# A change to a kernel

A Trainium2 kernel in Tile. Each change is traced through the code before it is run; then its result is given, and at the end why.

## The reference

~~~python
import math
import jax, jax.numpy as jnp
from jax import lax
import numpy as np
D_MODEL = 2048
BATCH = 1
SEQ = 512
DEPTH = 1
N_META = 16
BLOCK_Q = 128
SB_HEADS = 8
SB_HEAD_DIM = 128
SB_WIDTH = SB_HEADS * SB_HEAD_DIM
DIFF_HEADS = 8
DIFF_QK_DIM = 64
DIFF_V_DIM = 2 * DIFF_QK_DIM
DIFF_QK_WIDTH = DIFF_HEADS * 2 * DIFF_QK_DIM
DIFF_WIDTH = DIFF_HEADS * DIFF_V_DIM
MIX_WIDTH = SB_WIDTH + DIFF_WIDTH
IN_SIZES = (SB_WIDTH, SB_WIDTH, SB_WIDTH, SB_WIDTH,
            DIFF_QK_WIDTH, DIFF_QK_WIDTH, DIFF_WIDTH, DIFF_WIDTH)
IN_WIDTH = 4 * SB_WIDTH + 2 * DIFF_QK_WIDTH + 2 * DIFF_WIDTH
ROPE_THETA = 500000.0
ROT_DIM = DIFF_QK_DIM // 4
RMS_EPS = 1e-6
SUBLN_EPS = 1e-5
kernel_name = "hybrid_stickbreak_diffattn_layer"
def rms_norm(x, w, eps=RMS_EPS):
    xf = x.astype(jnp.float32)
    y = xf * lax.rsqrt(jnp.mean(xf * xf, axis=-1, keepdims=True) + eps)
    return (y * w.astype(jnp.float32)).astype(x.dtype)
def lambda_init_for(layer):
    return 0.8 - 0.6 * math.exp(-0.3 * layer)
def partial_rope(x, cos, sin):
    half = ROT_DIM // 2
    c = cos[None, :, None, None, :]
    s = sin[None, :, None, None, :]
    x1 = x[..., :half]
    x2 = x[..., half:ROT_DIM]
    return jnp.concatenate([x1 * c - x2 * s, x2 * c + x1 * s, x[..., ROT_DIM:]], axis=-1)
def stick_breaking_block(q, k, v, q_pos, k_pos):
    z = jnp.einsum('bhqd,bhkd->bhqk', q, k) / math.sqrt(q.shape[-1])
    mask = k_pos[None, :] < q_pos[:, None]
    log_beta = jax.nn.log_sigmoid(z)
    log_keep = jnp.where(mask, jax.nn.log_sigmoid(-z), 0.0)
    tail = lax.cumsum(log_keep, axis=3, reverse=True) - log_keep
    a = jnp.where(mask, jnp.exp(log_beta + tail), 0.0)
    return jnp.einsum('bhqk,bhkd->bhqd', a, v)
def diff_attention_block(q, k, v, lam, q_pos, k_pos):
    s = jnp.einsum('bhcqd,bhckd->bhcqk', q, k) / math.sqrt(q.shape[-1])
    mask = k_pos[None, :] <= q_pos[:, None]
    p = jax.nn.softmax(jnp.where(mask, s, -jnp.inf), axis=-1)
    w = p[:, :, 0] - lam * p[:, :, 1]
    return jnp.einsum('bhqk,bhkd->bhqd', w, v)
def setup_inputs(seed: int = 0) -> dict:
    key = jax.random.key(seed)
    ks = jax.random.split(key, 13)
    f32 = jnp.float32
    x = jax.random.normal(ks[0], (BATCH, SEQ, D_MODEL), f32)
    meta = jax.random.normal(ks[1], (N_META, D_MODEL), f32)
    norm_w = 1.0 + 0.02 * jax.random.normal(ks[2], (DEPTH, D_MODEL), f32)
    w_in = jax.random.normal(ks[3], (DEPTH, D_MODEL, IN_WIDTH), f32) * D_MODEL ** -0.5
    q_norm_w = 1.0 + 0.02 * jax.random.normal(ks[4], (DEPTH, DIFF_QK_DIM), f32)
    k_norm_w = 1.0 + 0.02 * jax.random.normal(ks[5], (DEPTH, DIFF_QK_DIM), f32)
    lambda_q1 = 0.1 * jax.random.normal(ks[6], (DEPTH, DIFF_QK_DIM), f32)
    lambda_k1 = 0.1 * jax.random.normal(ks[7], (DEPTH, DIFF_QK_DIM), f32)
    lambda_q2 = 0.1 * jax.random.normal(ks[8], (DEPTH, DIFF_QK_DIM), f32)
    lambda_k2 = 0.1 * jax.random.normal(ks[9], (DEPTH, DIFF_QK_DIM), f32)
    subln_w = 1.0 + 0.02 * jax.random.normal(ks[10], (DEPTH, DIFF_V_DIM), f32)
    w_out = jax.random.normal(ks[11], (DEPTH, MIX_WIDTH, D_MODEL), f32) * MIX_WIDTH ** -0.5
    return {"x": x, "meta": meta, "norm_w": norm_w, "w_in": w_in,
            "q_norm_w": q_norm_w, "k_norm_w": k_norm_w,
            "lambda_q1": lambda_q1, "lambda_k1": lambda_k1,
            "lambda_q2": lambda_q2, "lambda_k2": lambda_k2,
            "subln_w": subln_w, "w_out": w_out}
def reference(x, meta, norm_w, w_in, q_norm_w, k_norm_w, lambda_q1, lambda_k1,
              lambda_q2, lambda_k2, subln_w, w_out):
    f32 = jnp.float32
    b, seq = x.shape[0], x.shape[1]
    h = jnp.concatenate(
        [jnp.broadcast_to(meta[None].astype(x.dtype), (b, N_META, D_MODEL)), x], axis=1)
    t_all = h.shape[1]
    pos = jnp.arange(t_all, dtype=f32)
    inv_freq = ROPE_THETA ** (-jnp.arange(0, ROT_DIM, 2, dtype=f32) / ROT_DIM)
    ang = pos[:, None] * inv_freq[None, :]
    cos, sin = jnp.cos(ang), jnp.sin(ang)
    split_at = list(np.cumsum(IN_SIZES)[:-1])
    real_blocks = [(N_META + i * BLOCK_Q, N_META + (i + 1) * BLOCK_Q)
                   for i in range(seq // BLOCK_Q)]
    for l in range(DEPTH):
        last = l == DEPTH - 1
        q_start = N_META if last else 0
        blocks = ([] if last else [(0, N_META)]) + real_blocks
        lam_init = lambda_init_for(l)
        u = rms_norm(h, norm_w[l])
        proj = jnp.einsum('btd,de->bte', u, w_in[l])
        sb_q, sb_k, sb_v, sb_g, df_q, df_k, df_v, df_g = jnp.split(proj, split_at, axis=-1)
        def heads(t, n, d):
            return t.reshape(b, t.shape[1], n, d).transpose(0, 2, 1, 3).astype(f32)
        sbq = heads(sb_q[:, q_start:], SB_HEADS, SB_HEAD_DIM)
        sbk = heads(sb_k, SB_HEADS, SB_HEAD_DIM)
        sbv = heads(sb_v, SB_HEADS, SB_HEAD_DIM)
        dq = df_q.reshape(b, t_all, DIFF_HEADS, 2, DIFF_QK_DIM).astype(f32)
        dk = df_k.reshape(b, t_all, DIFF_HEADS, 2, DIFF_QK_DIM).astype(f32)
        dq = partial_rope(rms_norm(dq, q_norm_w[l]), cos, sin).transpose(0, 2, 3, 1, 4)
        dk = partial_rope(rms_norm(dk, k_norm_w[l]), cos, sin).transpose(0, 2, 3, 1, 4)
        dq = dq[:, :, :, q_start:]
        dv = heads(df_v, DIFF_HEADS, DIFF_V_DIM)
        lam = (jnp.exp(jnp.sum(lambda_q1[l].astype(f32) * lambda_k1[l].astype(f32)))
               - jnp.exp(jnp.sum(lambda_q2[l].astype(f32) * lambda_k2[l].astype(f32)))
               + lam_init)
        sb_outs, df_outs = [], []
        for (a, e) in blocks:
            q_pos = jnp.arange(a, e)
            k_pos = jnp.arange(e)
            qa, qe = a - q_start, e - q_start
            sb_outs.append(stick_breaking_block(
                sbq[:, :, qa:qe], sbk[:, :, :e], sbv[:, :, :e], q_pos, k_pos))
            df_outs.append(diff_attention_block(
                dq[:, :, :, qa:qe], dk[:, :, :, :e], dv[:, :, :e], lam, q_pos, k_pos))
        t_q = t_all - q_start
        sb_o = jnp.concatenate(sb_outs, axis=2).transpose(0, 2, 1, 3).reshape(b, t_q, SB_WIDTH)
        df_o = jnp.concatenate(df_outs, axis=2).transpose(0, 2, 1, 3)
        df_o = (rms_norm(df_o, subln_w[l], SUBLN_EPS) * (1.0 - lam_init)).reshape(b, t_q, DIFF_WIDTH)
        mixed = jnp.concatenate(
            [sb_o * jax.nn.silu(sb_g[:, q_start:].astype(f32)),
             df_o * jax.nn.silu(df_g[:, q_start:].astype(f32))], axis=-1).astype(h.dtype)
        y = jnp.einsum('bte,ed->btd', mixed, w_out[l])
        h = jnp.concatenate([h[:, :q_start], h[:, q_start:] + y], axis=1)
    return h[:, N_META:]
_drawn_inputs = setup_inputs
def setup_inputs(seed=0):
    import zlib
    import numpy as np
    out = dict(_drawn_inputs(seed))
    spreads = {}
    factors = {'norm_w': 3.761,
     'q_norm_w': 8.0,
     'k_norm_w': 8.0,
     'lambda_q1': 6.971,
     'lambda_k2': 8.0,
     'subln_w': 22.897}
    for name, (base, spread) in spreads.items():
        noise = np.random.default_rng([zlib.crc32(name.encode()), seed]).standard_normal(out[name].shape)
        drawn = base * np.exp(spread * noise) if base else spread * noise
        out[name] = __import__('jax').numpy.asarray(drawn.astype(out[name].dtype))
    for name, factor in factors.items():
        out[name] = (out[name] * factor).astype(out[name].dtype)
    return out
~~~

## The kernel

This version passes the check below. Parts that the changes do not touch are left out, as marked.

~~~python
import math
from contextlib import ExitStack
import numpy as np
import concourse.bacc as bacc
import concourse.bass as bass
import concourse.tile as tile
from concourse import mybir
from concourse.bass_utils import run_bass_kernel_spmd
F32 = mybir.dt.float32
F32R = mybir.dt.float32r
BF16 = mybir.dt.bfloat16
AF = mybir.ActivationFunctionType
ALU = mybir.AluOpType
AX = mybir.AxisListType
P = 128
META = 16
SEQ = 512
T = META + SEQ
QH = SEQ // 2
MH = META // 2
TH = QH + MH
KT = 16
NH = 8
NB = SEQ // P
NKB = 5
H = KT // 2
HO = H - 1
PACE = 0.23
NP = KT - 2 * HO
EPS = 1e-6
SUB_EPS = 1e-5
NEG = -1.0e30
SB_SCALE = 1.0 / math.sqrt(128.0)
DF_SCALE = 1.0 / 8.0
LAM_INIT = 0.8 - 0.6 * math.exp(-0.3 * 0)
C_ID, C_MSB, C_MDF, C_BLK, C_ONE = 0, 128, 256, 384, 512
C_COS = 640
C_SIN = C_COS + T
C_COL = C_SIN + T
C_N = C_COL + 8
M_NW, M_QW, M_KW, M_SW, M_LAM = 0, 16, 17, 18, 19
M_N = 19 + 256
SHUF = [(j + 8) if j < 8 else (j - 8) if j < 16 else j for j in range(32)]
B11, B21, B22, T1, T3, T4, T2 = range(7)
STEPS = (("a", "a11", B11), ("d", "s1", T1), ("a", "s2", T2), ("g", "s3", T3),
         ("b", "a12", B21), ("c", "a22", T4), ("e", "s4", B22))
def pairs():
    o = []
    for h in range(NH - 1):
        o += [("d_kv", h, 40 + h, 48 + h), ("d_qg", h, 32 + h, 56 + h)]
        o += [("s_kv", h, 8 + h, 16 + h), ("s_qg", h, h, 24 + h)]
    h = NH - 1
    o += [("d_kv", h, 40 + h, 48 + h), ("qq", h, 32 + h, h), ("s_kv", h, 8 + h, 16 + h), ("gg", h, 56 + h, 24 + h)]
    return o
def out_pairs():
    return [("o", 2 * i, 2 * i, 2 * i + 1) for i in range(8)]
def mix_order():
    return [e for h in range(NH) for e in (8 + h, h)]
def build(nc, tc, ctx, hT, win, wout, wpl, xT, prm, cst, out):
    V, S, G, PE = nc.vector, nc.scalar, nc.gpsimd, nc.tensor
    hp = tc.high_priority
    cp = ctx.enter_context(tc.tile_pool(name="cp", bufs=1))
    up = ctx.enter_context(tc.tile_pool(name="up", bufs=1))
    wp = ctx.enter_context(tc.tile_pool(name="wp", bufs=1))
    ap_ = ctx.enter_context(tc.tile_pool(name="ap", bufs=1))
    ww = ctx.enter_context(tc.tile_pool(name="ww", bufs=1))
    sp = ctx.enter_context(tc.tile_pool(name="sp", bufs=1))
    pp = ctx.enter_context(tc.tile_pool(name="pp", bufs=2, space=bass.MemoryType.PSUM))
    dp = ctx.enter_context(tc.tile_pool(name="dp", bufs=1, space=bass.MemoryType.DRAM))
    def ps_at(name):
        return pp.tile([P, 1024], F32, tag="at", name=name)
    def ps_pj(name):
        return pp.tile([P, 512], F32, tag="pj", name=name, bufs=4)
    def st_tile(name):
        return ww.tile([P, T], F32, tag="st", name=name, bufs=5)
    def w1_tile(name, dt=F32):
        return ww.tile([P, T], dt, tag="w1", name=name, bufs=2)
    def w3_tile(name, dt=F32):
        return ww.tile([P, T], dt, tag="w3", name=name, bufs=1)
    def sh_tile(name):
        return ww.tile([P, T], F32, tag="sh", name=name)
    half = lambda t: t.rearrange("p (c n) -> p c n", c=2)
    def place(t, c, q):
        return [(t[:, META + c * QH:META + (c + 1) * QH], slice(0, QH))] + (
            [] if q else [(t[:, c * MH:(c + 1) * MH], slice(QH, TH))])
    half_ps = lambda t: t.rearrange("p (c n) -> p c n", c=2)[:, :, :TH]
    def split(hi, lo, src, E=V):
        S.activation(hi, src, AF.Copy)
        E.tensor_tensor(lo, src, hi.bitcast(F32), op=ALU.subtract)
    nc.scalar.preload_act_table_set("natural_log_exp_and_others")
    pr = cp.tile([P, M_LAM], F32, name="pr")
    nc.scalar.dma_start(pr, prm[:, :M_LAM])
    plan = pairs() + out_pairs()
    last_in = len(pairs()) - 1
    raw = {}
    wops = {}
    QUADS = ("a11", "a21", "a22", "a12")
    def depth(s):
        return H if s <= last_in else HO
    def units(s):
        return slice(0, 4), slice(4, depth(s))
    def w_load(s, which):
        o = s - last_in - 1
        if which == "pl":
            t = (cos_t, sin_t)[s % 2][:, :2 * NP * P].rearrange("p (k n) -> p k n", n=P)
            nc.sync.dma_start(t, wpl[o])
        else:
            t = wp.tile([P, H, P], F32, tag="wr", name=f"wr{s}{which}", bufs=4)[:, :depth(s)]
            nc.sync.dma_start(t, (win[s] if o < 0 else wout[o])[QUADS.index(which)])
        raw[s, which] = t
    def w_loads(s):
        for which in () if s == len(plan) else QUADS if s <= last_in else (*QUADS, "pl"):
            w_load(s, which)
    def w_split(src, nm, spare=None):
        n = src.shape[1]
        if spare:
            hi, lo = (pool.tile([P, 4, P], F32R, tag=tag, name=nm + tag)[:, :n] for pool, tag in spare)
        else:
            hi = wp.tile([P, 4, P], F32R, tag="wh", name=nm + "_h", bufs=4)[:, :n]
            lo = wp.tile([P, 4, P], F32R, tag="wl", name=nm + "_l", bufs=4)[:, :n]
        split(hi, lo, src)
        return hi, lo
    SUMS = {"s1": ("a21", "a21", "a22", ALU.add), "s2": ("a11", "a21", "a11", ALU.subtract),
            "s3": ("a21", "a22", "a11", ALU.subtract), "s4": ("a12", "a12", "a11", ALU.subtract)}
    def w_sum(s, which, u):
        if which in SUMS:
            o, x, y, op = SUMS[which]
            E = {"s1": G, "s2": G, "s4": G, "s3": G}[which] if s == 0 else G
            with hp(offset=600):
                E.tensor_tensor(raw[s, o][:, u], raw[s, x][:, u], raw[s, y][:, u], op=op)
    def w_prep(s, which, u=None, summed=False, spare=None):
        for v in units(s) if u is None else (units(s)[u],):
            if which == "pl":
                v = slice(0, 2 * NP)
            elif not summed:
                w_sum(s, which, v)
            src = raw[s, SUMS[which][0] if which in SUMS else which]
            with hp(offset=600):
                wops.setdefault((s, which), []).append((v, *w_split(src[:, v], f"w{s}{which}{v.start}", spare)))
            if which == "pl":
                break
    def preps():
        for s in range(1, len(plan)):
            while (s, "a11") not in raw:
                yield
            for which in ("a11", "s1", "s2", "s3", "a12", "pl", "a22", "s4"):
                if which != "pl" or s > last_in:
                    w_prep(s, which)
                    yield
    ahead = preps()
    ut = [tuple(up.tile([P, 7, TH], F32R, name=f"ut{x}{k}") for x in "hl") for k in range(H)]
    us = [tuple(t.rearrange("p a n -> p (a n)")[:, k * T:(k + 1) * T] for t in ut[HO]) for k in range(NP)]
    def operands(k, x, y, n, E, L=V):
        hl = [t[:, :, :n] for t in ut[k]]
        xs, ys = half(x), half(y)
        split(*(t[:, B11] for t in hl), xs[:, 0])
        split(*(t[:, B21:B22 + 1] for t in hl), ys)
        for o, p, q in ((xs[:, 0], xs[:, 1], xs[:, 0]), (xs[:, 1], ys[:, 1], xs[:, 1]),
                        (ys[:, 1], ys[:, 1], xs[:, 0]), (ys[:, 0], ys[:, 0], ys[:, 1])):
            E.tensor_tensor(o, p, q, op=ALU.subtract)
        split(*(t[:, T1:T3 + 1] for t in hl), xs)
        split(*(t[:, T4:T2 + 1] for t in hl), ys, L)
    nw = lambda k: pr[:, M_NW + k:M_NW + k + 1]
    ones_in = cp.tile([P, P], F32, name="ident")
    V.memset(ones_in, 1.0 / 2048.0)
    cos_t = cp.tile([P, T], F32, name="cos_t")
    sin_t = cp.tile([P, T], F32, name="sin_t")
    rstd = cp.tile([P, T], F32, name="rstd")
    ps = ps_at("ps_ms")
    msv = half_ps(ps)
    hts = []
    for pool, tag, n in ((ww, "st", 5), (ww, "w1", 2), (ww, "w3", 1), (ww, "sh", 1), (sp, "vh", 1), (sp, "vl", 1)):
        hts += [pool.tile([P, T], F32, tag=tag, name=f"h_{tag}{j}", bufs=n) for j in range(n)]
    for pool, tag in ((sp, "sdk"), (ap_, "a")):
        t = pool.tile([P, 3, T], F32, tag=tag, name="h_" + tag)
# ... lines 176 to 178 left out
    ht = dict(zip(order_h, hts))
    def h_load(k):
        nc.sync.dma_start(ht[k], hT[k])
    for j, k in enumerate(order_h):
        h_load(k)
        if j in (3, 5, 6, 7):
            w_load(0, QUADS[(3, 5, 6, 7).index(j)])
    for j, k in enumerate(order_h):
        t = (cos_t, sin_t, rstd)[j % 3]
        if j in ():
            G.tensor_tensor(t, ht[k], ht[k], op=ALU.mult)
        else:
            S.activation(t, ht[k], AF.Square)
        for c in range(2):
            PE.matmul(msv[:, c], ones_in, t[:, c * TH:(c + 1) * TH], start=(j == 0), stop=(j == KT - 1))
        V.tensor_scalar(ht[k], ht[k], nw(k), None, op0=ALU.mult)
        if k >= H:
            operands(k - H, ht[k - H], ht[k], TH, (V, G, G, G, G, G, G, G)[k - H], (V, V, V, V, V, V, V, V)[k - H])
        if k - H == 1:
            for which in ("a11", "s1", "s2", "s3", "a12", "a22", "s4"):
                if which == "s2":
                    w_sum(0, "s2", units(0)[0])
                else:
                    w_prep(0, which, 0, False, spare.get(which))
    ident = ones_in
    nc.sync.dma_start(ident, cst[:, C_ID:C_ID + P])
    cols = cp.tile([P, 8], F32, name="cols")
    nc.sync.dma_start(cols, cst[:, C_COL:C_COL + 8])
    nc.sync.dma_start(cos_t, cst[:, C_COS:C_COS + T])
    nc.sync.dma_start(sin_t, cst[:, C_SIN:C_SIN + T])
    blk64, e0, one128 = cols[:, 0:2], cols[:, 2:3], cols[:, 4:6]
    stage = st_tile("stage")[:, :512]
    nc.sync.dma_start(stage, cst[:, P:640])
    idb = cp.tile([P, P], BF16, name="idb")
    V.tensor_copy(idb, ident)
    msb = cp.tile([P, P], BF16, name="msb")
    V.tensor_copy(msb, stage[:, C_MSB - P:C_MSB])
    mdf = cp.tile([P, P], BF16, name="mdf")
    V.tensor_copy(mdf, stage[:, C_MDF - P:C_MDF])
    ones = cp.tile([P, 8], F32, name="ones")
    one = [ones[:, j:j + 1] for j in range(4)].pop
    ones_t = one()
    V.memset(ones_t, 1.0)
    mhalf = cp.tile([P, 2 * NKB], F32, name="mhalf")
    V.memset(mhalf, -0.5)
    t = w1_tile("rin_t")
    ms = w3_tile("rin_ms")
    for c in range(2):
        for dst, sl in place(ms, c, False):
            V.tensor_scalar(dst, msv[:, c, sl], EPS, None, op0=ALU.add)
    S.activation(t, ms, AF.Ln)
    S.activation(rstd, t, AF.Exp, scale=-0.5)
    G.tensor_tensor(t, rstd, rstd, op=ALU.mult)
    V.tensor_tensor(t, ms, t, op=ALU.mult)
    V.tensor_scalar(t, t, -0.5, 1.5, op0=ALU.mult, op1=ALU.add)
    V.tensor_tensor(rstd, rstd, t, op=ALU.mult)
    rq = cp.tile([P, 4], F32, name="rq")
    rqs = cp.tile([P, 4], F32, name="rqs")
    nrqs = cp.tile([P, 4], F32, name="nrqs")
    rq2 = cp.tile([P, 4], F32, name="rq2")
    rk = cp.tile([P, NKB], F32, name="rk")
    rk2 = cp.tile([P, NKB], F32, name="rk2")
    V.memset(rk, 1.0)
    ps = ps_at("ps_rq")
    for i in range(NB):
        PE.matmul(ps[:, i:i + 1], rstd[:, META + P * i:META + P * (i + 1)], e0, start=True, stop=True)
    for i in range(NKB):
        m = min(P, T - P * i)
        PE.matmul(ps[:m, 4 + i:5 + i], rstd[:, P * i:P * i + m], e0, start=True, stop=True)
    V.tensor_copy(rq, ps[:, 0:4])
    V.tensor_copy(rk[:, 0:4], ps[:, 4:8])
    V.tensor_copy(rk[:META, 4:5], ps[:META, 8:9])
    V.tensor_scalar(rqs, rq, SB_SCALE, None, op0=ALU.mult)
    V.tensor_scalar(nrqs, rq, -SB_SCALE, None, op0=ALU.mult)
    V.tensor_tensor(rq2, rq, rq, op=ALU.mult)
    V.tensor_tensor(rk2, rk, rk, op=ALU.mult)
    nlam = one()
    lt = st_tile("lt")
    nc.sync.dma_start(lt[:, 128:384], prm[:, M_LAM:])
    lv = lt[:, 128:384].rearrange("p (a b d) -> p a b d", a=2, b=2)
    lt = lt[:, :128].rearrange("p (a d) -> p a d", a=2)
    ld = ones[:, 4:6]
    le = ones[:, 6:8]
    V.tensor_tensor(lt, lv[:, :, 0, :], lv[:, :, 1, :], op=ALU.mult)
    V.tensor_reduce(ld, lt, axis=AX.X, op=ALU.add)
    S.activation(le, ld, AF.Exp)
    V.tensor_tensor(nlam, le[:, 1:2], le[:, 0:1], op=ALU.subtract)
    V.tensor_scalar(nlam, nlam, -LAM_INIT, None, op0=ALU.add)
    qw8 = one()
    V.tensor_scalar(qw8, pr[:, M_QW:M_QW + 1], DF_SCALE, None, op0=ALU.mult)
    kw = pr[:, M_KW:M_KW + 1]
    sw8 = one()
    V.tensor_scalar(sw8, pr[:, M_SW:M_SW + 1], 1.0 - LAM_INIT, None, op0=ALU.mult)
    def mm(o, w, u, start, stop, more=False):
        PE.matmul(o, w[0], u[0], start=start, stop=False, skip_group_check=more)
        PE.matmul(o, w[0], u[1], start=False, stop=False, skip_group_check=more)
        PE.matmul(o, w[1], u[0], start=False, stop=stop, skip_group_check=more)
    def product(o, ws, b, start=True, stop=True, more=False, u=None):
        depth = ws[1][0].stop if len(ws) > 1 else 0
        m = o.shape[1]
        for v, *w in ws if u is None else (ws[u],):
            for k in range(v.start, v.stop):
                mm(o, [x[:, k - v.start] for x in w], [x[:, b, :m] for x in ut[k]],
                   start and k == 0, stop and k == depth - 1, more)
                yield
    def plain(o, e, c, ws, more):
        m = o.shape[1]
        for k in range(NP):
            mm(o, [x[:, e * NP + k] for x in ws[0][1:]], [x[:, c * TH:c * TH + m] for x in us[k]],
               False, more or k == NP - 1, more)
            yield
    def proj_pair(s, dst, base=None, wait=None):
        n = TH if plan[s][0].endswith("kv") else QH
        banks = {}
        def bank(x):
            if x not in banks:
                if s == 0 and x in "ec":
                    t = ps_at("pj0")
                    banks["e"], banks["c"] = t[:, :n], t[:, 512:512 + n]
                else:
                    banks[x] = ps_pj(f"pj{s}{x}")[:, :n]
            return banks[x]
        def copied(x):
            t = wp.tile([P, TH], F32, tag="ev", name=f"ev{s}_{x}", bufs=4)[:, :n]
            with hp(offset=600):
                S.activation(t, bank(x), AF.Copy)
            return t
        def add(x, y):
            with hp(offset=600):
                G.tensor_tensor(x, x, y, op=ALU.add)
        def final(x, e, c, y):
            if (s, "pl") in wops:
                yield from plain(bank(x), e, c, wops[s, "pl"], x == "g")
            if base:
                y = base(e, c)
            with hp(offset=600):
                for d, sl in dst(e, c):
                    V.tensor_tensor(d, bank(x)[:, sl], y[:, sl], op=ALU.add)
        if s == 0:
            for x, which, b in STEPS:
                if which != "s2":
                    yield from product(bank(x), wops[s, which], b, True, False, False, 0)
        elif s != last_in:
            w_loads(s + 1)
        for x, which, b in STEPS:
            more = which == "s2"
            if s == 0:
                if more:
                    w_prep(s, which, 0, True)
                w_prep(s, which, 1)
            whole = s > 0 or more
            yield from product(bank(x), wops[s, which], b, whole and not more, x in "agd" or s <= last_in, more, None if whole else 1)
            next(ahead, None)
            if which == "a11":
                m1 = copied(x)
                if base:
                    add(base(0, 0), m1)
            elif which == "s1":
                m5 = copied(x)
            elif which == "s3":
                m7 = copied(x)
                add(m7, u2)
                if base:
                    add(base(1, 0), m7)
            elif which == "s2":
                u2 = copied(x)
                add(m5, u2)
                if base:
                    add(base(0, 1), m5)
                    add(base(1, 1), m5)
            elif wait is None:
                yield from final(x, *{"b": (0, 0, m1), "e": (0, 1, m5), "c": (1, 0, m7)}[x])
            if s == 0 and which == "s3":
                w_loads(1)
        if wait:
            yield from wait()
            for x, e, c, y in (("b", 0, 0, m1), ("e", 0, 1, m5), ("c", 1, 0, m7)):
                yield from final(x, e, c, y)
        yield from final("g", 1, 1, m5)
        next(ahead, None)
    at_off = [0, 256, 640, 1152]
    a_all = ap_.tile([P, 1152 + T], F32, tag="a", name="a_all")
    G.memset(a_all, 0.0)
    a_t = [a_all[:, at_off[i]:at_off[i] + min(P * (i + 2), T)] for i in range(NB)]
    def v_tiles(raw_v, nm):
        G.tensor_tensor(raw_v, raw_v, rstd, op=ALU.mult)
        pt = ps_at(nm + "_pt")
        for b in range(NKB):
            m = min(P, T - b * P)
            PE.transpose(pt[:m, b * P:(b + 1) * P], raw_v[:, b * P:b * P + m], ident)
        vh = sp.tile([P, NKB, P], F32R, tag="vh", name=nm + "_vh")
        vl = sp.tile([P, NKB, P], F32R, tag="vl", name=nm + "_vl")
        pv = pt[:, :NKB * P].rearrange("p (b n) -> p b n", b=NKB)
        split(vh[:, :4], vl[:, :4], pv[:, :4])
        split(vh[:META, 4], vl[:META, 4], pv[:META, 4])
        return vh, vl
    def gate(g, nm, w_tile):
        gf = g[:, META:]
        G.tensor_tensor(gf, gf, rstd[:, META:], op=ALU.mult)
        sg = w_tile(nm + "_sg")[:, :SEQ]
        S.activation(sg, gf, AF.Sigmoid)
        G.tensor_tensor(gf, gf, sg, op=ALU.mult)
        return gf
    def s_views(ps, i):
        n = META + P * (i + 1)
        if n <= 512:
            return n, ps[:, :n], [(ps[:, :max(n, 256)], slice(0, max(n, 256)))], ps[:, n - P:n]
        v = half_ps(ps)
        return n, v, [(v[:, c], slice(c * TH, (c + 1) * TH)) for c in range(2)], v[:, 1, TH - P:]
    def sview(t, i):
        return t if i < 3 else half(t)
    def pv_product(vh, vl, nm, res, gate, tail, last=False):
# ... lines 391 to 394 left out
        def turned(b):
# ... lines 396 to 404 left out
            h, l = (ap_.tile([P, SEQ - starts[b % 2]], F32R, tag=f"at{x}{b % 2}",
# ... lines 406 to 433 left out
    mixed_d = [dp.tile([P, SEQ], F32, tag=f"mix{e}", name=f"mixd{e}") for e in range(16)]
    order = mix_order()
    projected = []
    def mixed(e, gs):
        if e in order[-2:]:
            hi, lo = us[order.index(e) - 2 * HO]
            split(half(hi)[:, :, :QH], half(lo)[:, :, :QH], half(gs))
        else:
            nc.sync.dma_start(mixed_d[e], gs)
    def sb_keys(hd, rk_, kst):
        nm = f"sb{hd}"
        yield 0.5
        G.tensor_tensor(rk_, rk_, rstd, op=ALU.mult)
        sk = sp.tile([P, 2, T], F32R, tag="sdk", name=nm + "_sk")
        split(sk[:, 0], sk[:, 1], rk_)
        kst.append(sk)
    def sb_head(hd, kst, rv, rq_, rg):
        nm = f"sb{hd}"
        sk = kst[0]
        kh, kl = sk[:, 0], sk[:, 1]
        qh, ql = (sp.tile([P, SEQ], F32R, tag=f"dq{j}", name=f"{nm}_q{j}") for j in range(2))
# ... lines 455 to 481 left out
        V.tensor_tensor(gs, po, gs, op=ALU.mult)
        mixed(hd, gs)
        yield 1
    lo_half, hi_half = slice(0, 64), slice(64, 128)
    halves = (lo_half, hi_half)
    def rope(x, ts, nm):
        n = ts.stop - ts.start
        sh = sh_tile(nm + "_sh")[:, :n]
        V.stream_shuffle(sh, x, SHUF)
        G.tensor_tensor(sh, sh, sin_t[:, ts], op=ALU.mult)
        G.tensor_tensor(x, x, cos_t[:, ts], op=ALU.mult)
        V.tensor_tensor(x, x, sh, op=ALU.add)
    def small(nb, nm):
        return sp.tile([P, nb, 2], F32, tag="sm", name=nm, bufs=4)
    def rows_rsqrt(ms, nb, scale, scale2, eps, nm):
        bc = [P, nb, 2]
        m, r = small(nb, nm + "_m"), small(nb, nm + "_r")
        if scale2 is None:
            V.tensor_scalar(m, ms, eps, None, op0=ALU.add)
        else:
            V.tensor_tensor(m, ms, scale2.unsqueeze(2).to_broadcast(bc), op=ALU.mult)
            V.tensor_scalar(m, m, eps, None, op0=ALU.add)
        G.tensor_tensor(r, m, mhalf[:, :2 * nb].rearrange("p (a c) -> p a c", c=2), op=ALU.pow)
        if scale is not None:
            V.tensor_tensor(r, r, scale.unsqueeze(2).to_broadcast(bc), op=ALU.mult)
        return r
    def diff_q(hd, q, qst):
        nm = f"df{hd}"
        qf = q[:, META:]
        qsq = w1_tile(nm + "_qsq")[:, :SEQ]
        S.activation(qsq, qf, AF.Square)
        S.activation(qf, qf, AF.Copy, scale=qw8)
        yield 1.5
        pm = ps_at(nm + "_qm")
        for i in range(NB):
            PE.matmul(pm[:, 2 * i:2 * i + 2], qsq[:, i * P:(i + 1) * P], blk64, start=True, stop=True)
        r = rows_rsqrt(pm[:, 0:8].rearrange("p (a c) -> p a c", c=2), NB, rq, rq2, EPS, nm + "_q")
        rope(qf, slice(META, T), nm + "_q")
        for c in range(2):
            t = sp.tile([P, SEQ], F32R, tag=f"dq{c}", name=f"{nm}_qs{c}")
            h = halves[c]
            S.activation(t[h], qf[h], AF.Copy)
            V.tensor_tensor(t[halves[1 - c]], qf[h], t[h].bitcast(F32), op=ALU.subtract)
            qst.append(t)
        qst.append(r)
        yield 4
    def diff_k(hd, k, kst):
        nm = f"df{hd}"
        ksq = w1_tile(nm + "_ksq")
        S.activation(ksq, k, AF.Square)
        S.activation(k, k, AF.Copy, scale=kw)
        yield 1.5
        pm = ps_at(nm + "_km")
        for b in range(NKB):
            m = min(P, T - b * P)
            PE.matmul(pm[:m, 2 * b:2 * b + 2], ksq[:, b * P:b * P + m], blk64, start=True, stop=True)
        mk = small(NKB, nm + "_mk")
        G.memset(mk, 1.0)
        V.tensor_copy(mk[:, :4], pm[:, 0:8].rearrange("p (a c) -> p a c", c=2))
        V.tensor_copy(mk[:META, 4], pm[:META, 8:10])
        r = rows_rsqrt(mk, NKB, rk, rk2, EPS, nm + "_k")
        rd = dp.tile([2, T], F32, tag="rd", name=nm + "_rd", bufs=2)
        for c in range(2):
            nc.sync.dma_start(rd[c:c + 1, :4 * P].rearrange("o (b p) -> p (o b)", p=P), r[:, :4, c])
            nc.sync.dma_start(rd[c:c + 1, 4 * P:].rearrange("o p -> p o"), r[:META, 4:5, c])
        bc = w3_tile(nm + "_bc")
        for c in range(2):
            nc.sync.dma_start(bc[halves[c]], rd[c:c + 1, :].to_broadcast([64, T]))
        rope(k, slice(0, T), nm + "_k")
        V.tensor_tensor(k, k, bc, op=ALU.mult)
        dk = sp.tile([P, 3, T], F32R, tag="sdk", name=nm + "_dk")
        tl = dk[:, 2]
        for c in range(2):
            th, h = dk[:, c], halves[c]
            S.activation(th[h], k[h], AF.Copy)
            V.tensor_tensor(tl[h], k[h], th[h].bitcast(F32), op=ALU.subtract)
            V.tensor_copy(th[halves[1 - c]], th[h].bitcast(F32))
        kst.append(dk)
        yield 1
    def diff_head(hd, kst, rv, rq_, rg):
        nm = f"df{hd}"
        qst = []
        yield from diff_q(hd, rq_, qst)
        rqn = qst.pop()
        dk = kst[0]
        for i in range(NB):
            qs = slice(i * P, (i + 1) * P)
            pts = []
            sums = sp.tile([P, 2], F32, tag="sums", name=f"{nm}_sum{i}", bufs=2)
            for c in range(2):
                n, view, spans, diag = s_views(ps_at(f"{nm}_s{i}{c}"), i)
                for j, (o, cs) in enumerate(spans):
                    PE.matmul(o, qst[c][:, qs], dk[:, c, cs], start=True, stop=False)
                    if j == len(spans) - 1:
                        PE.matmul(diag, idb, mdf, start=False, stop=False)
                    PE.matmul(o, qst[c][halves[c], qs], dk[halves[c], 2, cs], start=False, stop=True)
                mxn = sp.tile([P, 1], F32, tag="mxn", name=f"{nm}_mx{i}{c}", bufs=4)
                V.tensor_reduce(mxn, view, axis=AX.XY if i == 3 else AX.X, op=ALU.max, negate=True)
                V.tensor_tensor(mxn, mxn, rqn[:, i, c:c + 1], op=ALU.mult)
                pt = (w1_tile, w3_tile)[c](f"{nm}_p{i}{c}")[:, :n]
                S.activation(sview(pt, i), view, AF.Exp, bias=mxn, scale=rqn[:, i, c:c + 1],
                             accum_out=sums[:, c:c + 1])
                pts.append(pt)
            rec = sp.tile([P, 2], F32, tag="rec", name=f"{nm}_rec{i}", bufs=2)
            V.reciprocal(rec, sums)
            cf = sp.tile([P, 1], F32, tag="cf", name=f"{nm}_cf{i}", bufs=2)
            V.tensor_tensor(cf, rec[:, 1:2], nlam, op=ALU.mult)
            V.tensor_scalar(pts[0], pts[0], rec[:, 0:1], None, op0=ALU.mult)
            V.scalar_tensor_tensor(a_t[i][:, :n], pts[1], cf, pts[0], op0=ALU.mult, op1=ALU.add)
            yield (2.2, 3.3, 2.5, 4.5)[i]
        vh, vl = v_tiles(rv, nm)
        yield 1
        res = []
        yield from pv_product(vh, vl, nm, res, lambda: gate(rg[0], nm, w3_tile), hd == NH - 1)
        po, gs = res
        osq = w1_tile(nm + "_osq")[:, :SEQ]
        S.activation(osq, po, AF.Square)
        V.tensor_tensor(gs, po, gs, op=ALU.mult)
        yield 2
        pm = ps_at(nm + "_om")
        for i in range(NB):
            PE.matmul(pm[:, 2 * i:2 * i + 2], osq[:, i * P:(i + 1) * P], one128, start=True, stop=True)
        r = rows_rsqrt(pm[:, 0:8].rearrange("p (a c) -> p a c", c=2), NB, None, None, SUB_EPS, nm + "_o")
        rd = dp.tile([1, SEQ], F32, tag="ro", name=nm + "_ro", bufs=2)
        nc.sync.dma_start(rd.rearrange("o (b p) -> p (o b)", p=P), r[:, :, 0])
        bc = w3_tile(nm + "_bo")[:, :SEQ]
        nc.sync.dma_start(bc, rd.to_broadcast([P, SEQ]))
        V.scalar_tensor_tensor(gs, gs, sw8, bc, op0=ALU.mult, op1=ALU.mult)
        mixed(8 + hd, gs)
        yield 1
    class Pace:
        def __init__(self):
            self.gen, self.left = None, 0.0
        def start(self, gen):
            self.drain()
            self.gen, self.left = gen, 0.0
        def tick(self, n=1.0):
            self.left -= n
            while self.gen is not None and self.left <= 0:
                x = next(self.gen, None)
                if x is None:
                    self.gen = None
                else:
                    self.left += x
        def drain(self):
            while self.gen is not None:
                self.left = 0
                self.tick(0)
    pace, early = Pace(), Pace()
    def step(*paces):
        for p in paces:
            p.tick(PACE)
    def kv_pair(s, kst):
        res = [st_tile(f"o{s}{x}") for x in "ab"]
        for _ in proj_pair(s, lambda e, c: place(res[e], c, False)):
            step(pace)
        early.start((diff_k if plan[s][0] == "d_kv" else sb_keys)(plan[s][1], res[0], kst))
        return res[1]
    def q_pair(s, *paces):
        res = [st_tile(f"o{s}{x}") for x in "ab"]
        for _ in proj_pair(s, lambda e, c: place(res[e], c, True)):
            step(early, *paces)
        early.drain()
        return res
    for s in range(0, last_in + 1, 4):
        hd = plan[s][1]
# ... lines 648 to 656 left out
        else:
# ... lines 658 to 662 left out
                def tick(self, n):
                    if "a" in projected:
                        Pace.tick(self, n)
            tail = Tail()
            tail.gen = sb_head(hd, kst, v, q, gates[1])
            for x, t in zip(gates, q_pair(s + 3, pace, tail)):
                x.append(t)
            projected.append("u")
            pace.drain()
            pace = tail
    pace.tick(0)
    for k in range(HO):
        pace.tick(0)
        t = wp.tile([P, 2, SEQ], F32, tag="wr", name=f"mr{k}", bufs=4)
        for j in range(2):
            nc.sync.dma_start(t[:, j], mixed_d[order[k + j * HO]])
        operands(k, t[:, 0], t[:, 1], QH, (V, G, V, G, G, G, G)[k], (V, V, V, V, V, G, V)[k])
    w_loads(last_in + 1)
    for _ in range(3):
        next(ahead)
    def last_head():
        while pace.gen is not None:
            yield
    for s in range(last_in + 1, len(plan)):
        last = s == len(plan) - 1
        rows = plan[s][2:]
        xr = [st_tile(f"xr{s}_{e}")[:, :SEQ] for e in range(2)]
        for t, r in zip(xr, rows):
            nc.sync.dma_start(t, xT[r])
        part = lambda e, c: half(xr[e])[:, c]
        for _ in proj_pair(s, lambda e, c: [(part(e, c), slice(0, QH))], part,
# ... lines 694 to 720 left out
def quadrants(w, es, n):
    o = np.empty((len(es), 4, P, n, P), np.float32)
    for s, e in enumerate(es):
        for q, (j, c) in enumerate(((0, 0), (1, 0), (1, 1), (0, 1))):
            o[s, q] = w[c * n:(c + 1) * n, :, e[j], :].transpose(1, 0, 2)
    return o
def kernel(x, meta, norm_w, w_in, q_norm_w, k_norm_w, lambda_q1, lambda_k1,
# ... lines 728 to 737 left out
    wp = np.stack([o4[2 * HO:, :, es, :].transpose(1, 2, 0, 3).reshape(P, 2 * NP, P) for es in oes])
    xT = np.ascontiguousarray(x[0].T.reshape(16, P, SEQ))
    lam = np.concatenate([f(a).reshape(64) for a in (lambda_q1, lambda_k1, lambda_q2, lambda_k2)])
    prm = np.concatenate([
        f(norm_w)[0].reshape(KT, P).T,
        np.tile(f(q_norm_w)[0], 2)[:, None],
        np.tile(f(k_norm_w)[0], 2)[:, None],
# ... lines 745 to 750 left out
    args = [nc.dram_tensor(n, a.shape, mybir.dt.from_np(a.dtype), kind="ExternalInput").ap()
            for n, a in arrays.items()]
    out = nc.dram_tensor("out_0_dram", (2048, SEQ), F32, kind="ExternalOutput").ap()
# ... lines 754 to 758 left out
~~~

## The check

Each version is built for the chip and then run in the instruction-level simulator with its race detector on. The run must end, and the outputs must be finite and agree with the reference within bounds. A version can fail by a data race, a semaphore race, a deadlock, NaN or inf, wrong values, a read of memory that it has not written, or a refusal by the build. The simulator fills memory that was never written with NaN and refuses most reads of bytes that still belong to an earlier tile. Tile gives a tile its slot at its first write; tiles of one tag take their slots in the order in which the code first writes them, while other ready work may be reordered; a deadlock over slots is found when the kernel is built.

## Change 1, to the kernel above

~~~diff
--- before.py
+++ after.py
@@ -25,7 +25,7 @@
 NKB = 5
 H = KT // 2
 HO = H - 1
-PACE = 0.23
+PACE = 0.218
 NP = KT - 2 * HO
 EPS = 1e-6
 SUB_EPS = 1e-5
@@ -95,6 +95,7 @@
     raw = {}
     wops = {}
     QUADS = ("a11", "a21", "a22", "a12")
+    LOADS = ("a21","a22","a11","a12")
     def depth(s):
         return H if s <= last_in else HO
     def units(s):
@@ -109,7 +110,8 @@
             nc.sync.dma_start(t, (win[s] if o < 0 else wout[o])[QUADS.index(which)])
         raw[s, which] = t
     def w_loads(s):
-        for which in () if s == len(plan) else QUADS if s <= last_in else (*QUADS, "pl"):
+        order = QUADS if s in (1, last_in + 1) else LOADS
+        for which in () if s == len(plan) else order if s <= last_in else (*order, "pl"):
             w_load(s, which)
     def w_split(src, nm, spare=None):
         n = src.shape[1]
@@ -125,9 +127,8 @@
     def w_sum(s, which, u):
         if which in SUMS:
             o, x, y, op = SUMS[which]
-            E = {"s1": G, "s2": G, "s4": G, "s3": G}[which] if s == 0 else G
             with hp(offset=600):
-                E.tensor_tensor(raw[s, o][:, u], raw[s, x][:, u], raw[s, y][:, u], op=op)
+                (V if (which, u.start) in () and s == 0 else G).tensor_tensor(raw[s, o][:, u], raw[s, x][:, u], raw[s, y][:, u], op=op)
     def w_prep(s, which, u=None, summed=False, spare=None):
         for v in units(s) if u is None else (units(s)[u],):
             if which == "pl":
@@ -141,7 +142,7 @@
                 break
     def preps():
         for s in range(1, len(plan)):
-            while (s, "a11") not in raw:
+            while (s, "a12") not in raw:
                 yield
             for which in ("a11", "s1", "s2", "s3", "a12", "pl", "a22", "s4"):
                 if which != "pl" or s > last_in:
@@ -150,15 +151,16 @@
     ahead = preps()
     ut = [tuple(up.tile([P, 7, TH], F32R, name=f"ut{x}{k}") for x in "hl") for k in range(H)]
     us = [tuple(t.rearrange("p a n -> p (a n)")[:, k * T:(k + 1) * T] for t in ut[HO]) for k in range(NP)]
-    def operands(k, x, y, n, E, L=V):
+    def operands(k, x, y, n, E, L=V, E2=None, E3=None, E4=None):
         hl = [t[:, :, :n] for t in ut[k]]
         xs, ys = half(x), half(y)
         split(*(t[:, B11] for t in hl), xs[:, 0])
+        E.tensor_tensor(xs[:, 0], xs[:, 1], xs[:, 0], op=ALU.subtract)
+        (E2 or E).tensor_tensor(xs[:, 1], ys[:, 1], xs[:, 1], op=ALU.subtract)
+        split(*(t[:, T1:T3 + 1] for t in hl), xs)
         split(*(t[:, B21:B22 + 1] for t in hl), ys)
-        for o, p, q in ((xs[:, 0], xs[:, 1], xs[:, 0]), (xs[:, 1], ys[:, 1], xs[:, 1]),
-                        (ys[:, 1], ys[:, 1], xs[:, 0]), (ys[:, 0], ys[:, 0], ys[:, 1])):
-            E.tensor_tensor(o, p, q, op=ALU.subtract)
-        split(*(t[:, T1:T3 + 1] for t in hl), xs)
+        (E3 or E).tensor_tensor(ys[:, 1], ys[:, 1], xs[:, 0], op=ALU.subtract)
+        (E4 or E).tensor_tensor(ys[:, 0], ys[:, 0], ys[:, 1], op=ALU.subtract)
         split(*(t[:, T4:T2 + 1] for t in hl), ys, L)
     nw = lambda k: pr[:, M_NW + k:M_NW + k + 1]
     ones_in = cp.tile([P, P], F32, name="ident")
@@ -193,7 +195,8 @@
             PE.matmul(msv[:, c], ones_in, t[:, c * TH:(c + 1) * TH], start=(j == 0), stop=(j == KT - 1))
         V.tensor_scalar(ht[k], ht[k], nw(k), None, op0=ALU.mult)
         if k >= H:
-            operands(k - H, ht[k - H], ht[k], TH, (V, G, G, G, G, G, G, G)[k - H], (V, V, V, V, V, V, V, V)[k - H])
+            operands(k - H, ht[k - H], ht[k], TH, (V, G, G, G, G, G, G, G)[k - H], V,
+                     *(dict(V=V, G=G)["VGGGGGGG"[k - H] if z == 0 else "VGGGGGGG"[k - H] if z == 1 else "VGGGGGGG"[k - H]] for z in range(3)))
         if k - H == 1:
             for which in ("a11", "s1", "s2", "s3", "a12", "a22", "s4"):
                 if which == "s2":
@@ -206,20 +209,22 @@
     nc.sync.dma_start(cols, cst[:, C_COL:C_COL + 8])
     nc.sync.dma_start(cos_t, cst[:, C_COS:C_COS + T])
     nc.sync.dma_start(sin_t, cst[:, C_SIN:C_SIN + T])
-    blk64, e0, one128 = cols[:, 0:2], cols[:, 2:3], cols[:, 4:6]
+    e0, one128 = cols[:, 2:3], cols[:, 4:6]
     stage = st_tile("stage")[:, :512]
     nc.sync.dma_start(stage, cst[:, P:640])
     idb = cp.tile([P, P], BF16, name="idb")
     V.tensor_copy(idb, ident)
     msb = cp.tile([P, P], BF16, name="msb")
     V.tensor_copy(msb, stage[:, C_MSB - P:C_MSB])
+    blk = cp.tile([P, P], F32R, name="blk")
+    V.tensor_copy(blk, stage[:, C_BLK - P:C_BLK])
     mdf = cp.tile([P, P], BF16, name="mdf")
     V.tensor_copy(mdf, stage[:, C_MDF - P:C_MDF])
     ones = cp.tile([P, 8], F32, name="ones")
     one = [ones[:, j:j + 1] for j in range(4)].pop
     ones_t = one()
     V.memset(ones_t, 1.0)
-    mhalf = cp.tile([P, 2 * NKB], F32, name="mhalf")
+    mhalf = cp.tile([P, 2 * NB], F32, name="mhalf")
     V.memset(mhalf, -0.5)
     t = w1_tile("rin_t")
     ms = w3_tile("rin_ms")
@@ -235,23 +240,12 @@
     rq = cp.tile([P, 4], F32, name="rq")
     rqs = cp.tile([P, 4], F32, name="rqs")
     nrqs = cp.tile([P, 4], F32, name="nrqs")
-    rq2 = cp.tile([P, 4], F32, name="rq2")
-    rk = cp.tile([P, NKB], F32, name="rk")
-    rk2 = cp.tile([P, NKB], F32, name="rk2")
-    V.memset(rk, 1.0)
     ps = ps_at("ps_rq")
     for i in range(NB):
         PE.matmul(ps[:, i:i + 1], rstd[:, META + P * i:META + P * (i + 1)], e0, start=True, stop=True)
-    for i in range(NKB):
-        m = min(P, T - P * i)
-        PE.matmul(ps[:m, 4 + i:5 + i], rstd[:, P * i:P * i + m], e0, start=True, stop=True)
     V.tensor_copy(rq, ps[:, 0:4])
-    V.tensor_copy(rk[:, 0:4], ps[:, 4:8])
-    V.tensor_copy(rk[:META, 4:5], ps[:META, 8:9])
     V.tensor_scalar(rqs, rq, SB_SCALE, None, op0=ALU.mult)
     V.tensor_scalar(nrqs, rq, -SB_SCALE, None, op0=ALU.mult)
-    V.tensor_tensor(rq2, rq, rq, op=ALU.mult)
-    V.tensor_tensor(rk2, rk, rk, op=ALU.mult)
     nlam = one()
     lt = st_tile("lt")
     nc.sync.dma_start(lt[:, 128:384], prm[:, M_LAM:])
@@ -331,19 +325,19 @@
             next(ahead, None)
             if which == "a11":
                 m1 = copied(x)
-                if base:
+                if base and not wait:
                     add(base(0, 0), m1)
             elif which == "s1":
                 m5 = copied(x)
             elif which == "s3":
                 m7 = copied(x)
                 add(m7, u2)
-                if base:
+                if base and not wait:
                     add(base(1, 0), m7)
             elif which == "s2":
                 u2 = copied(x)
                 add(m5, u2)
-                if base:
+                if base and not wait:
                     add(base(0, 1), m5)
                     add(base(1, 1), m5)
             elif wait is None:
@@ -352,6 +346,8 @@
                 w_loads(1)
         if wait:
             yield from wait()
+            for e, c, m in ((0, 0, m1), (1, 0, m7), (0, 1, m5), (1, 1, m5)):
+                add(base(e, c), m)
             for x, e, c, y in (("b", 0, 0, m1), ("e", 0, 1, m5), ("c", 1, 0, m7)):
                 yield from final(x, e, c, y)
         yield from final("g", 1, 1, m5)
@@ -493,63 +489,43 @@
         V.tensor_tensor(x, x, sh, op=ALU.add)
     def small(nb, nm):
         return sp.tile([P, nb, 2], F32, tag="sm", name=nm, bufs=4)
-    def rows_rsqrt(ms, nb, scale, scale2, eps, nm):
-        bc = [P, nb, 2]
-        m, r = small(nb, nm + "_m"), small(nb, nm + "_r")
-        if scale2 is None:
-            V.tensor_scalar(m, ms, eps, None, op0=ALU.add)
-        else:
-            V.tensor_tensor(m, ms, scale2.unsqueeze(2).to_broadcast(bc), op=ALU.mult)
-            V.tensor_scalar(m, m, eps, None, op0=ALU.add)
-        G.tensor_tensor(r, m, mhalf[:, :2 * nb].rearrange("p (a c) -> p a c", c=2), op=ALU.pow)
-        if scale is not None:
-            V.tensor_tensor(r, r, scale.unsqueeze(2).to_broadcast(bc), op=ALU.mult)
+    def normed(x, nm, w, tiles):
+        n = x.shape[1]
+        sq = w1_tile(nm + "sq")[:, :n]
+        V.tensor_tensor(x, x, rstd[:, T - n:], op=ALU.mult)
+        S.activation(sq, x, AF.Square)
+        S.activation(x, x, AF.Copy, scale=w)
+        split(*tiles, sq)
+        ps = ps_at(nm + "m")
+        ps = ps[:, None, :n] if n == SEQ else half_ps(ps)
+        m = ps.shape[2]
+        yield 1.0
+        for c in range(n // m):
+            for j, t in enumerate(tiles):
+                PE.matmul(ps[:, c], blk, t[:, c * m:(c + 1) * m], start=(j == 0), stop=(j == 1))
+        r = w3_tile(nm + "r")[:, :n]
+        V.tensor_scalar(r.rearrange("p (c m) -> p c m", m=m), ps, EPS, None, op0=ALU.add)
+        G.tensor_tensor(r, r, mhalf[:, :1].to_broadcast([P, n]), op=ALU.pow)
         return r
     def diff_q(hd, q, qst):
-        nm = f"df{hd}"
+        nm = f"df{hd}_q"
         qf = q[:, META:]
-        qsq = w1_tile(nm + "_qsq")[:, :SEQ]
-        S.activation(qsq, qf, AF.Square)
-        S.activation(qf, qf, AF.Copy, scale=qw8)
-        yield 1.5
-        pm = ps_at(nm + "_qm")
-        for i in range(NB):
-            PE.matmul(pm[:, 2 * i:2 * i + 2], qsq[:, i * P:(i + 1) * P], blk64, start=True, stop=True)
-        r = rows_rsqrt(pm[:, 0:8].rearrange("p (a c) -> p a c", c=2), NB, rq, rq2, EPS, nm + "_q")
-        rope(qf, slice(META, T), nm + "_q")
-        for c in range(2):
-            t = sp.tile([P, SEQ], F32R, tag=f"dq{c}", name=f"{nm}_qs{c}")
+        ts = [sp.tile([P, SEQ], F32R, tag=f"dq{c}", name=f"{nm}s{c}") for c in range(2)]
+        r = yield from normed(qf, nm, qw8, ts)
+        rope(qf, slice(META, T), nm)
+        V.tensor_tensor(qf, qf, r, op=ALU.mult)
+        for c, t in enumerate(ts):
             h = halves[c]
             S.activation(t[h], qf[h], AF.Copy)
             V.tensor_tensor(t[halves[1 - c]], qf[h], t[h].bitcast(F32), op=ALU.subtract)
-            qst.append(t)
-        qst.append(r)
+        qst += ts
         yield 4
     def diff_k(hd, k, kst):
-        nm = f"df{hd}"
-        ksq = w1_tile(nm + "_ksq")
-        S.activation(ksq, k, AF.Square)
-        S.activation(k, k, AF.Copy, scale=kw)
-        yield 1.5
-        pm = ps_at(nm + "_km")
-        for b in range(NKB):
-            m = min(P, T - b * P)
-            PE.matmul(pm[:m, 2 * b:2 * b + 2], ksq[:, b * P:b * P + m], blk64, start=True, stop=True)
-        mk = small(NKB, nm + "_mk")
-        G.memset(mk, 1.0)
-        V.tensor_copy(mk[:, :4], pm[:, 0:8].rearrange("p (a c) -> p a c", c=2))
-        V.tensor_copy(mk[:META, 4], pm[:META, 8:10])
-        r = rows_rsqrt(mk, NKB, rk, rk2, EPS, nm + "_k")
-        rd = dp.tile([2, T], F32, tag="rd", name=nm + "_rd", bufs=2)
-        for c in range(2):
-            nc.sync.dma_start(rd[c:c + 1, :4 * P].rearrange("o (b p) -> p (o b)", p=P), r[:, :4, c])
-            nc.sync.dma_start(rd[c:c + 1, 4 * P:].rearrange("o p -> p o"), r[:META, 4:5, c])
-        bc = w3_tile(nm + "_bc")
-        for c in range(2):
-            nc.sync.dma_start(bc[halves[c]], rd[c:c + 1, :].to_broadcast([64, T]))
-        rope(k, slice(0, T), nm + "_k")
-        V.tensor_tensor(k, k, bc, op=ALU.mult)
-        dk = sp.tile([P, 3, T], F32R, tag="sdk", name=nm + "_dk")
+        nm = f"df{hd}_k"
+        dk = sp.tile([P, 3, T], F32R, tag="sdk", name=nm)
+        r = yield from normed(k, nm, kw, [dk[:, c] for c in range(2)])
+        rope(k, slice(0, T), nm)
+        V.tensor_tensor(k, k, r, op=ALU.mult)
         tl = dk[:, 2]
         for c in range(2):
             th, h = dk[:, c], halves[c]
@@ -562,7 +538,6 @@
         nm = f"df{hd}"
         qst = []
         yield from diff_q(hd, rq_, qst)
-        rqn = qst.pop()
         dk = kst[0]
         for i in range(NB):
             qs = slice(i * P, (i + 1) * P)
@@ -577,9 +552,8 @@
                     PE.matmul(o, qst[c][halves[c], qs], dk[halves[c], 2, cs], start=False, stop=True)
                 mxn = sp.tile([P, 1], F32, tag="mxn", name=f"{nm}_mx{i}{c}", bufs=4)
                 V.tensor_reduce(mxn, view, axis=AX.XY if i == 3 else AX.X, op=ALU.max, negate=True)
-                V.tensor_tensor(mxn, mxn, rqn[:, i, c:c + 1], op=ALU.mult)
                 pt = (w1_tile, w3_tile)[c](f"{nm}_p{i}{c}")[:, :n]
-                S.activation(sview(pt, i), view, AF.Exp, bias=mxn, scale=rqn[:, i, c:c + 1],
+                S.activation(sview(pt, i), view, AF.Exp, bias=mxn,
                              accum_out=sums[:, c:c + 1])
                 pts.append(pt)
             rec = sp.tile([P, 2], F32, tag="rec", name=f"{nm}_rec{i}", bufs=2)
@@ -601,7 +575,9 @@
         pm = ps_at(nm + "_om")
         for i in range(NB):
             PE.matmul(pm[:, 2 * i:2 * i + 2], osq[:, i * P:(i + 1) * P], one128, start=True, stop=True)
-        r = rows_rsqrt(pm[:, 0:8].rearrange("p (a c) -> p a c", c=2), NB, None, None, SUB_EPS, nm + "_o")
+        m, r = small(NB, nm + "_om"), small(NB, nm + "_or")
+        V.tensor_scalar(m, pm[:, 0:8].rearrange("p (a c) -> p a c", c=2), SUB_EPS, None, op0=ALU.add)
+        G.tensor_tensor(r, m, mhalf.rearrange("p (a c) -> p a c", c=2), op=ALU.pow)
         rd = dp.tile([1, SEQ], F32, tag="ro", name=nm + "_ro", bufs=2)
         nc.sync.dma_start(rd.rearrange("o (b p) -> p (o b)", p=P), r[:, :, 0])
         bc = w3_tile(nm + "_bo")[:, :SEQ]
@@ -670,13 +646,20 @@
             projected.append("u")
             pace.drain()
             pace = tail
+    def staging(k):
+        if k == 4:
+            return cos_t[:, :SEQ], sin_t[:, :SEQ]
+        if k == 6:
+            return [st_tile(f"mr{k}{x}")[:, :SEQ] for x in "ab"]
+        t = wp.tile([P, 2, SEQ], F32, tag="wr", name=f"mr{k}", bufs=4)
+        return t[:, 0], t[:, 1]
     pace.tick(0)
     for k in range(HO):
         pace.tick(0)
-        t = wp.tile([P, 2, SEQ], F32, tag="wr", name=f"mr{k}", bufs=4)
+        t = staging(k)
         for j in range(2):
-            nc.sync.dma_start(t[:, j], mixed_d[order[k + j * HO]])
-        operands(k, t[:, 0], t[:, 1], QH, (V, G, V, G, G, G, G)[k], (V, V, V, V, V, G, V)[k])
+            nc.sync.dma_start(t[j], mixed_d[order[k + j * HO]])
+        operands(k, *t, QH, (V, G, V, G, G, G, G)[k], (V, V, V, V, V, G, V)[k])
     w_loads(last_in + 1)
     for _ in range(3):
         next(ahead)
~~~

### Trace

1. The hunks, in order.
- PACE goes from 0.23 to 0.218, so interleaved code moves later. Tag `wr` loads in `w_loads` get an order LOADS, except for s = 1 and s = last_in+1. `w_sum` always uses G.
- `preps` waits for "a12". `operands` is reordered, with an engine per subtraction.
- `blk` [128,128] F32R is new. `blk64`, `rq2`, `rk`, `rk2` go. `mhalf` shrinks to 8 columns.
- In `proj_pair` the base adds move behind `wait()`.
- `normed` replaces `rows_rsqrt` and the DRAM bounce `rd`; it uses tags w1, w3, at, dq0/dq1 and sdk. The Exp loses its scale.
- `staging` uses cos_t/sin_t for k = 4 and two st tiles for k = 6.

2. Loads. Does the new order mix up quadrants? `w_load` indexes `QUADS.index(which)` and keys `raw[s, which]`, so the data follows its name. For s = 1: s1 sets a21 = a21+a22, s2 sets a11 = a21−a11, s3 sets a21 = a22−a11, s4 sets a12 = a12−a11. Slots therefore come free as a21 (after s3), a22, a11, a12, which is the LOADS order. "a12" ends both orders, so `preps` never reaches an unloaded quadrant, and "pl" is loaded in the same call.

3. Count of preps. In s = 0, `w_loads(1)` comes after s3's `next`, leaving a12, a22, s4 and the final call: four preps (a11, s1, s2, s3). In s = 1 the call after a11 prepares a12, the next a22, then s4, all before steps 5 to 7. A middle pair has eight calls for seven preps. For output pairs, three calls precede the first, and eight calls meet eight preps after it. No `wops` key is missing.

4. `operands`. Old and new both form xs0 = xs1−xs0, xs1 = ys1−xs1, ys1 = ys1−xs0, ys0 = ys0−ys1. The B11 split reads xs0 before its overwrite, the B21:B22 split reads ys before ys1 changes, and the T1:T3 split reads the finished xs. All operands are SBUF, so G is legal. Values are unchanged.

5. Arithmetic of `normed`. x becomes x·rstd, sq is taken before the weight, and x is then scaled by w. The block matmul puts each 64-row mean on all rows of its half, if the left-out constants hold 1/64 there; `stage` covers cst columns 128 to 639, so columns 384 to 511 were loaded. EPS is added and pow −0.5 taken. RoPE swaps rows 0–7 with 8–15 inside one half, so multiplying by r afterwards commutes. rstd is now in both q and k, and DF_SCALE is in qw8, so the Exp needs only bias = −max. The mask's −1e30 no longer gets a positive multiplier and still gives zero.

6. Shapes. For q, n = 512: ps is [128,1,512], m = 512, one trip in one bank. For k, n = 528: `half_ps` gives [128,2,264], m = 264; c = 0 and c = 1 are columns 0:264 and 264:528 in two banks. Each group starts at j = 0 and stops at j = 1; the Trainium skill's rule that an opening matmul clears a whole bank's bits does no harm with one group per bank. V has one PSUM input. G's pow reads r and a column of `mhalf` broadcast, both SBUF.

7. Unwritten bytes? `place(..., False)` fills all 528 columns of k; q is read only from META. `split` writes every element of dk[:,0], dk[:,1] and both dq tiles before the matmuls. dk[:,2] is written half by half before its matmul. The rewriting of dk[:,c] follows matmul reads of the same tile, which Tile orders; V and S producers likewise get waits.

8. Can sdk deadlock? It has one slot, and diff_k now writes it before the first yield, holding a w1 tile until the slot comes. That slot may belong to the preceding `sk`. If many sb_head reads of sk were issued later in code and needed both w1 slots, a cycle would exist. The tail runs during the whole d_kv projection: 7 products × 8 = 56 ticks, 56 × 0.218 = 12.21 units against 12.88, before diff_k begins. sb_head's yields and tags are left out. The printed lines show no cycle; this stays a possibility.

9. sdk the other way: diff_head's i = 3 comes at 1+4+2.2+3.3+2.5 = 13.0 units, tick 60, step 4 of the next pair if pace starts at zero; sb_keys writes sk at step 3. So sk's write is coded before those dk reads. It waits for dk's release, while the i = 3 work takes no slot from sk's write and may be scheduled ahead. This closes without a cycle. The old figures were tick 59 and step 3, also after the write.

10. dq slots. diff_q is inside diff_head, and `Pace.start` drains its predecessor before installing a generator. The actual start call is left out. With that drain, sb_head's readers of dq are coded earlier and can release it.

11. `staging`. cos_t and sin_t are last read by RoPE, then filled by DMA, consumed by `operands`, then filled again by "pl"; the same tiles order all of that. For k = 6 the sources are order[6] = 11 and order[13] = 6, neither among the last two, so both come from DRAM. The two st tiles precede the xr tiles in code. Could an xr tile waiting on sb_head block the products? The base adds now follow `wait()`, so no ev addition stands between. m1, m5, u2 and m7 fill exactly the four ev slots of one pair. Each base quarter is added once on either path.

12. Removed names. rk, rk2, rq2, blk64 and rows_rsqrt have no printed users left; rqn goes with its pop. The diff_o code uses mhalf as 4 × 2 = 8 columns, its full width.

13. Space, padded to 32 bytes: ut 16×7392 = 118272; ww 9×2112 = 19008; wp 16384+8192+8192+4224 = 36992; a 6720; printed sp tags 16128; old cp about 8032. That is 205152 without the `at` tiles, whose `starts` are left out, against about 208 KiB usable. Four such tiles take up to 8192, so the total is tight and cannot be formed. Change: blk +512, rq2/rk/rk2 −96, mhalf −32, four sm slots −128, net +256. This narrow growth remains as a build risk.

14. Weighing. No certain fault appears. The riskiest new access is the early write of dk under sdk; the 56 ticks given to the tail beforehand make it likely that sk's readers are already coded, though sb_head is unseen. Second is 256 bytes in a nearly full SBUF. Arithmetic, order and initialisation all close, so the forecast is a pass.

Verdict before the run: it passes the check (chance of passing: 77 in 100).

### Result

The version passed the check.

## Why change 1 passed

A near version gave wrong values:

~~~text
output 0 (1, 512, 2048): relative error 3.218e+00 (under 2e-2 is asked for); farthest at (0, 251, 1219): -899.303466796875 for 25.67392921447754
~~~

From that version to this one (the hunks that bear on the fault; 10 others are left out):

~~~diff
--- before.py
+++ after.py
@@ -152,14 +152,14 @@
     ut = [tuple(up.tile([P, 7, TH], F32R, name=f"ut{x}{k}") for x in "hl") for k in range(H)]
     us = [tuple(t.rearrange("p a n -> p (a n)")[:, k * T:(k + 1) * T] for t in ut[HO]) for k in range(NP)]
-    def operands(k, x, y, n, E, L=V):
+    def operands(k, x, y, n, E, L=V, E2=None, E3=None, E4=None):
         hl = [t[:, :, :n] for t in ut[k]]
         xs, ys = half(x), half(y)
         split(*(t[:, B11] for t in hl), xs[:, 0])
         E.tensor_tensor(xs[:, 0], xs[:, 1], xs[:, 0], op=ALU.subtract)
-        E.tensor_tensor(xs[:, 1], ys[:, 1], xs[:, 1], op=ALU.subtract)
+        (E2 or E).tensor_tensor(xs[:, 1], ys[:, 1], xs[:, 1], op=ALU.subtract)
         split(*(t[:, T1:T3 + 1] for t in hl), xs)
         split(*(t[:, B21:B22 + 1] for t in hl), ys)
-        E.tensor_tensor(ys[:, 1], ys[:, 1], xs[:, 0], op=ALU.subtract)
-        E.tensor_tensor(ys[:, 0], ys[:, 1], ys[:, 0], op=ALU.subtract)
+        (E3 or E).tensor_tensor(ys[:, 1], ys[:, 1], xs[:, 0], op=ALU.subtract)
+        (E4 or E).tensor_tensor(ys[:, 0], ys[:, 0], ys[:, 1], op=ALU.subtract)
         split(*(t[:, T4:T2 + 1] for t in hl), ys, L)
     nw = lambda k: pr[:, M_NW + k:M_NW + k + 1]
~~~

The easiest place to break was the rewrite of `operands`, where a loop over four triples became four separate subtractions between moved `split` calls. With `T4 = b21 − T2`, the slot order `B11, B21, B22, T1, T3, T4, T2` puts `ys[:, 0]` into T4 and `ys[:, 1]` into T2. The line that keeps this right is `(E4 or E).tensor_tensor(ys[:, 0], ys[:, 0], ys[:, 1], op=ALU.subtract)`, the same operand order as the old triple `(ys[:, 0], ys[:, 0], ys[:, 1])`.

The near version had `E.tensor_tensor(ys[:, 0], ys[:, 1], ys[:, 0], op=ALU.subtract)`, so T4 was negated. Only the step `("c", "a22", T4)` reads T4, and "c" is finished as e = 1, c = 0, in every input pair and every output pair.

The message fits. Its farthest point is token 251, below `QH` = 256, so c = 0; column 1219 lies in row 1219 // 128 = 9, the odd member of its pair, so e = 1. The values stay finite, as a sign error leaves them. Wrong input projections also spread through attention, so likely other quarters were off as well. The deciding rule is arithmetic in the code: subtraction does not commute, and a22 needs T4 with the sign that the other products assume.

On a chip. No chip run of this version is shown, and a pass in the simulator leaves that open.

The trace in hindsight. Step 4 decided it: it recomputed "ys0 = ys0−ys1" against the old triple and checked that each split reads its half before the overwrite. Step 11 is loosely worded where it says "no ev addition stands between": `add(m5, u2)` and `add(m7, u2)` still come before `wait()`. They do not touch xr, so its conclusion holds.

Recounted and correct: 56 × 0.218 = 12.21, tick 60, 205152 bytes, net +256 bytes.

The pass settles the doubts in steps 8 (sdk cycle), 5 (block constants of 1/64) and 13 (space). Steps 5, 8, 10 and 13 leaned on left-out lines and said so.

To carry over. When a loop of in-place subtractions is unrolled or reordered, recompute each result with its operand order and the slot it is split into, and check that every read of the old value precedes its overwrite.
